# A change to a kernel

A Trainium2 kernel in Tile. Each change is traced through the code before it is run; then its result is given, and at the end why.

## The reference

~~~python
import math
import jax, jax.numpy as jnp
from jax import lax
import numpy as np
D_MODEL = 1024
BATCH = 1
SEQ = 512
DEPTH = 2
CHUNK = 64
Q_BLOCK = 128
EPS = 1e-6
ROPE_THETA = 10000.0
SB_HEAD_DIM = 64
SB_WIDTH = D_MODEL // 2
SB_HEADS = SB_WIDTH // SB_HEAD_DIM
DF_HEAD_DIM = 64
DF_WIDTH = D_MODEL - SB_WIDTH
DF_HEADS = DF_WIDTH // (2 * DF_HEAD_DIM)
MIX_WIDTH = SB_WIDTH + DF_WIDTH
PROJ_WIDTH = 3 * SB_WIDTH + 3 * DF_WIDTH
D_FF = 4 * D_MODEL
kernel_name = "hybrid_stickbreak_diffattn_sqrelu"
def rmsnorm(x, g):
    xf = x.astype(jnp.float32)
    y = xf * lax.rsqrt(jnp.mean(xf * xf, axis=-1, keepdims=True) + EPS) * g.astype(jnp.float32)
    return y.astype(x.dtype)
def rope(x, pos):
    d = x.shape[-1]
    inv = 1.0 / (ROPE_THETA ** (jnp.arange(0, d, 2, dtype=jnp.float32) / d))
    ang = pos.astype(jnp.float32)[:, None] * inv[None, :]
    ang = jnp.concatenate([ang, ang], axis=-1)
    shape = (1, x.shape[1]) + (1,) * (x.ndim - 3) + (d,)
    cos = jnp.cos(ang).reshape(shape)
    sin = jnp.sin(ang).reshape(shape)
    xf = x.astype(jnp.float32)
    x1, x2 = xf[..., : d // 2], xf[..., d // 2:]
    rot = jnp.concatenate([-x2, x1], axis=-1)
    return (xf * cos + rot * sin).astype(x.dtype)
def stick_breaking_attention(q, k, v):
    B, S, H, d = q.shape
    nb = S // Q_BLOCK
    scale = d ** -0.5
    kh = k.transpose(0, 2, 1, 3)
    vh = v.transpose(0, 2, 1, 3)
    qb = q.transpose(0, 2, 1, 3).reshape(B, H, nb, Q_BLOCK, d).transpose(2, 0, 1, 3, 4)
    kpos = jnp.arange(S)
    qpos = kpos.reshape(nb, Q_BLOCK)
    def block(args):
        qblk, qp = args
        z = jnp.einsum('bhqd,bhkd->bhqk', qblk, kh).astype(jnp.float32) * scale
        strict = kpos[None, :] < qp[:, None]
        log_beta = jax.nn.log_sigmoid(z)
        log_keep = jnp.where(strict, jax.nn.log_sigmoid(-z), 0.0)
        between = lax.cumsum(log_keep, axis=log_keep.ndim - 1, reverse=True) - log_keep
        w = jnp.where(strict, jnp.exp(log_beta + between), 0.0)
        return jnp.einsum('bhqk,bhkd->bhqd', w.astype(vh.dtype), vh)
    out = lax.map(block, (qb, qpos))
    return out.transpose(1, 0, 3, 2, 4).reshape(B, S, H * d)
def differential_attention(q, k, v, lam):
    B, S, H, _, d = q.shape
    dv = v.shape[-1]
    nb = S // Q_BLOCK
    scale = d ** -0.5
    kh = k.transpose(0, 2, 3, 1, 4)
    vh = v.transpose(0, 2, 1, 3)
    qb = q.transpose(0, 2, 3, 1, 4).reshape(B, H, 2, nb, Q_BLOCK, d).transpose(3, 0, 1, 2, 4, 5)
    kchunk = jnp.arange(S) // CHUNK
    qpos = jnp.arange(S).reshape(nb, Q_BLOCK)
    neg = jnp.finfo(jnp.float32).min
    def block(args):
        qblk, qp = args
        s = jnp.einsum('bhmqd,bhmkd->bhmqk', qblk, kh).astype(jnp.float32) * scale
        allowed = kchunk[None, :] <= (qp // CHUNK)[:, None]
        p = jax.nn.softmax(jnp.where(allowed, s, neg), axis=-1)
        attn = p[:, :, 0] - lam * p[:, :, 1]
        return jnp.einsum('bhqk,bhkd->bhqd', attn.astype(vh.dtype), vh)
    out = lax.map(block, (qb, qpos))
    return out.transpose(1, 0, 3, 2, 4).reshape(B, S, H, dv)
def setup_inputs(seed: int = 0) -> dict:
    key = jax.random.key(seed)
    ks = jax.random.split(key, 14)
    f32 = jnp.float32
    out_scale = (2.0 * DEPTH) ** -0.5
    x = jax.random.normal(ks[0], (BATCH, SEQ, D_MODEL), f32)
    w_in = jax.random.normal(ks[1], (DEPTH, D_MODEL, PROJ_WIDTH), f32) * D_MODEL ** -0.5
    w_o = jax.random.normal(ks[2], (DEPTH, MIX_WIDTH, D_MODEL), f32) * (MIX_WIDTH ** -0.5) * out_scale
    attn_norm = 1.0 + 0.02 * jax.random.normal(ks[3], (DEPTH, D_MODEL), f32)
    subln_norm = 1.0 + 0.02 * jax.random.normal(ks[4], (DEPTH, 2 * DF_HEAD_DIM), f32)
    lam_q1 = 0.1 * jax.random.normal(ks[5], (DEPTH, DF_HEAD_DIM), f32)
    lam_k1 = 0.1 * jax.random.normal(ks[6], (DEPTH, DF_HEAD_DIM), f32)
    lam_q2 = 0.1 * jax.random.normal(ks[7], (DEPTH, DF_HEAD_DIM), f32)
    lam_k2 = 0.1 * jax.random.normal(ks[8], (DEPTH, DF_HEAD_DIM), f32)
    mlp_norm = 1.0 + 0.02 * jax.random.normal(ks[9], (DEPTH, D_MODEL), f32)
    w_ff1 = jax.random.normal(ks[10], (DEPTH, D_MODEL, D_FF), f32) * D_MODEL ** -0.5
    w_ff2 = jax.random.normal(ks[11], (DEPTH, D_FF, D_MODEL), f32) * (D_FF ** -0.5) * out_scale
    final_norm = 1.0 + 0.02 * jax.random.normal(ks[12], (D_MODEL,), f32)
    return {"x": x, "w_in": w_in, "w_o": w_o, "attn_norm": attn_norm,
            "subln_norm": subln_norm, "lam_q1": lam_q1, "lam_k1": lam_k1,
            "lam_q2": lam_q2, "lam_k2": lam_k2, "mlp_norm": mlp_norm,
            "w_ff1": w_ff1, "w_ff2": w_ff2, "final_norm": final_norm}
def reference(x, w_in, w_o, attn_norm, subln_norm, lam_q1, lam_k1, lam_q2, lam_k2,
              mlp_norm, w_ff1, w_ff2, final_norm):
    B, S, _ = x.shape
    pos = jnp.arange(S)
    splits = np.cumsum([SB_WIDTH, SB_WIDTH, SB_WIDTH, DF_WIDTH, DF_WIDTH]).tolist()
    for l in range(DEPTH):
        h = rmsnorm(x, attn_norm[l])
        proj = jnp.einsum('bsd,de->bse', h, w_in[l])
        sb_q, sb_k, sb_v, df_q, df_k, df_v = jnp.split(proj, splits, axis=-1)
        sb_out = stick_breaking_attention(
            sb_q.reshape(B, S, SB_HEADS, SB_HEAD_DIM),
            sb_k.reshape(B, S, SB_HEADS, SB_HEAD_DIM),
            sb_v.reshape(B, S, SB_HEADS, SB_HEAD_DIM))
        lambda_init = 0.8 - 0.6 * math.exp(-0.3 * l)
        lam = (jnp.exp(jnp.sum(lam_q1[l].astype(jnp.float32) * lam_k1[l].astype(jnp.float32)))
               - jnp.exp(jnp.sum(lam_q2[l].astype(jnp.float32) * lam_k2[l].astype(jnp.float32)))
               + lambda_init)
        dq = rope(df_q.reshape(B, S, DF_HEADS, 2, DF_HEAD_DIM), pos)
        dk = rope(df_k.reshape(B, S, DF_HEADS, 2, DF_HEAD_DIM), pos)
        dvv = df_v.reshape(B, S, DF_HEADS, 2 * DF_HEAD_DIM)
        df_heads = differential_attention(dq, dk, dvv, lam)
        df_out = (rmsnorm(df_heads, subln_norm[l]) * (1.0 - lambda_init)).reshape(B, S, DF_WIDTH)
        mixed = jnp.concatenate([sb_out, df_out.astype(sb_out.dtype)], axis=-1)
        x = x + jnp.einsum('bse,ed->bsd', mixed, w_o[l])
        h = rmsnorm(x, mlp_norm[l])
        u = jnp.square(jax.nn.relu(jnp.einsum('bsd,df->bsf', h, w_ff1[l])))
        x = x + jnp.einsum('bsf,fd->bsd', u, w_ff2[l])
    return rmsnorm(x, final_norm)
_drawn_inputs = setup_inputs
def setup_inputs(seed=0):
    import zlib
    import numpy as np
    out = dict(_drawn_inputs(seed))
    spreads = {}
    factors = {'attn_norm': 4.3, 'subln_norm': 8.0, 'mlp_norm': 3.566, 'final_norm': 2.888}
    for name, (base, spread) in spreads.items():
        noise = np.random.default_rng([zlib.crc32(name.encode()), seed]).standard_normal(out[name].shape)
        drawn = base * np.exp(spread * noise) if base else spread * noise
        out[name] = __import__('jax').numpy.asarray(drawn.astype(out[name].dtype))
    for name, factor in factors.items():
        out[name] = (out[name] * factor).astype(out[name].dtype)
    return out
~~~

## The kernel

This version passes the check below. Parts that the changes do not touch are left out, as marked.

~~~python
import math
from contextlib import ExitStack
import concourse.bass as bass
import concourse.tile as tile
from concourse import mybir
from concourse.masks import make_identity
from concourse._compat import with_exitstack
F32 = mybir.dt.float32
F32R = mybir.dt.float32r
BF16 = mybir.dt.bfloat16
AF = mybir.ActivationFunctionType
ALU = mybir.AluOpType
AX = mybir.AxisListType
PSUM = bass.MemoryType.PSUM
P = 128
S = 512
D = 1024
L = 2
FF = 4096
KC = D // P
FC = FF // P
GROUPS = 4
GP = FC // GROUPS // 2
EPS = 1e-6
SCALE = 0.125
NEG = -1.0e30
MMC = 0.000422
ORDER = ("d0", "w0", "d1", "d2", "d3", "w2", "s0", "u0", "s1", "s2", "s3", "u2")
LAG2, LAG3, KSB = 2, 3, 8
MTB = 1
TB = 6
WARM = 8
RA, RB = (24, 26), (32, 31)
MAN = ()
_CTX = {}
DLY_R, DLY_D, DLY_S, DLY_Q = 3.5, 10.2, 9.0, 6.0
TAIL, ATT, DENSE, CAP = 6.0, 53.0, 145.0, 0.1
FORMS = ("11", "x3", "x2", "21", "x1", "x4", "22")
FORMS2 = ("11", "x3", "21", "x2", "x1", "x4", "22")
SIDE = {"11": 0, "x4": 1, "21": 2, "x1": 3, "x3": 4, "x2": 5, "22": 6}
HOME = {"11": 0, "x1": 0, "x3": 1, "x2": 1, "x4": 1, "22": 2, "21": 2}
CHAIN = {"11": "X", "x2": "X", "x1": "X", "22": "X", "x3": "V", "x4": "V", "21": "Y"}
SUMS = {"11": (1, 0), "x3": (0, 1), "x2": (0, 0), "21": (1, 0), "x1": (0, 1), "x4": (0, 0), "22": (1, 1)}
QUADS = ("11", "12", "22", "21")
SBQ, SBK, SBV, DFQ, DFK, DFV = (i * 512 for i in range(6))
def _unit_list():
    units = []
    def qk(l, cq, ck, b):
        units.append(("p", l, cq + b * P))
        units.append(("p", l, ck + b * P))
    for l in range(L):
        for item in ORDER:
# ... lines 53 to 58 left out
            else:
                for half in range(2):
                    units.append(("v", l, (SBV if item[0] == "u" else DFV) + b * P, half))
        for half in (1, 0):
            for j in range(4):
                units.append(("o", l, half, j))
        for g in range(GROUPS):
            if g == 0:
                units.extend(("1", l, f) for f in range(2 * GP))
            else:
                units.extend(("s", l, g, j, form) for j in range(2) for form in FORMS)
            for form in FORMS2:
                for c in range(GP // 2):
                    units.append(("f", l, g, form, c))
    return units
_UNITS = _unit_list()
_INDEX = {u: i for i, u in enumerate(_UNITS)}
_RING = [i for i, u in enumerate(_UNITS) if u[0] not in "fs"]
_SLOT = {u: n for n, u in enumerate(_RING)}
_QUAD = [(l, g, q, c) for l in range(L) for g in range(GROUPS) for c in range(GP // 2) for q in QUADS]
_FIRST = [(l, g, j, q) for l in range(L) for g in range(1, GROUPS) for j in range(2) for q in QUADS]
class _Weights:
    def __init__(self, nc, dram, rawp, splp):
        self.nc, self.dram, self.rawp = nc, dram, rawp
        self.loaded = self.split = self.used = self.turn = 0
        self.raw, self.tiles, self.home, self.then = {}, {}, {}, {}
        self.depth = 3
        self.limit = len(_RING) // L
        self.eager = False
        self.pools = [splp]
        self.owner = {}
        self.rest_of = {}
    def load(self, n):
        while self.loaded < min(n, self.limit):
            i = _RING[self.loaded]
            t = self.rawp.tile([P, 1024], F32, tag="raw", name=f"raw{i}")
            self.nc.sync.dma_start(t, self.dram[self.loaded])
            self.raw[i] = t
            self.loaded += 1
    def round(self, o, src):
        if self.eager:
            return self.nc.vector.tensor_copy(o, src)
        return self.nc.scalar.activation(o, src, AF.Copy)
    def split_part(self, i, a, b):
# ... lines 103 to 105 left out
        if i not in self.tiles:
# ... lines 107 to 109 left out
            hi = self.pools[k // 2].tile([P, 1024], F32R, tag="whi", name=f"whi{i}")
            lo = self.pools[k // 2].tile([P, 1024], F32R, tag="wlo", name=f"wlo{i}")
# ... lines 112 to 115 left out
        self.last = h, nc.vector.tensor_tensor(
            out=lo[:, a:b], in0=raw[:, a:b], in1=hi[:, a:b].bitcast(F32), op=ALU.subtract)
    def spot(self, i):
        n = 2 * len(self.pools) if _UNITS[i][0] in "1fs" else 2
        return self.turn % n if self.turn < n else 0
# ... lines 121 to 135 left out
    def next(self, kind, alone=False):
        i = self.used
        assert _UNITS[i][0] in kind
        self.used += 1
        if i > 0 and not alone:
            self.do_split(i + 2 * len(self.pools), i)
        return self.tiles.pop(i)
@with_exitstack
def trunk(ctx, tc, opened, xT, w, w2, w1, gfin, lamv, cos, sin, out):
    nc = tc.nc
    cp = ctx.enter_context(tc.tile_pool(name="cp", bufs=1))
    wraw = ctx.enter_context(tc.tile_pool(name="wraw", bufs=3))
    wspl = ctx.enter_context(tc.tile_pool(name="wspl", bufs=2))
    ps = ctx.enter_context(tc.tile_pool(name="ps", bufs=2, space=PSUM))
    dp = ctx.enter_context(tc.tile_pool(name="dp", bufs=1, space=bass.MemoryType.DRAM))
    banks = {"t": 2, "mm": 2, "s": 3, "o": 1}
    turn = [0]
    ring = [0]
    def bank(tag, name):
        if tag == "any":
            tag = ("mm", "s", "s", "mm", "s")[turn[0] % 5]
            turn[0] += 1
        ring[0] += tag == "s"
        return ps.tile([P, 512], F32, tag=tag, name=name, bufs=banks[tag])
    if MAN:
        ctx.enter_context(tc.manual_schedule(engines={getattr(mybir.EngineType, e) for e in MAN}))
    W = _Weights(nc, w, wraw, wspl)
    cp.tile([P, 32], F32, tag="lead", name="lead")
    begin = cp.tile([P, 192], F32, tag="begin", name="begin")
    g_all, W.first = begin[:, 0:64], begin[:, 64:192]
    x = cp.tile([P, KC, S], F32, tag="x", name="x")
    h_hi = cp.tile([P, KC, S], F32R, tag="h_hi", name="h_hi")
    h_lo = cp.tile([P, KC, S], F32R, tag="h_lo", name="h_lo")
    norms = cp.tile([P, 2, S], F32, tag="norms", name="norms")
    ssq, rbc = norms[:, 0, :], norms[:, 1, :]
    waves = cp.tile([P, 2, S], F32, tag="waves", name="waves")
    cos_t, sin_t = waves[:, 0, :], waves[:, 1, :]
    edge = cp.tile([P, S], F32, tag="edge", name="edge")
    ident = edge[:, 384:512]
    lam_sm = cp.tile([P, L, 2], F32, tag="lamsm", name="lam_sm")
    lam_ex = cp.tile([P, L, 2], F32, tag="lamex", name="lam_ex")
    raws = [wraw.tile([P, 1024], F32, tag="raw", name=f"raw{i}") for i in range(2)]
# ... lines 178 to 188 left out
    mhalf = cp.tile([P, 4], F32, tag="mhalf", name="mhalf")
    nc.vector.memset(mhalf, -0.5)
    nc.gpsimd.memset(edge[:, 0:384], 0.0)
    prime = cp.tile([P, 1], F32, tag="prime", name="prime")
# ... lines 193 to 197 left out
    def gcol(which, l, c):
        i = {"attn": l * 8, "mlp": 16 + l * 8, "final": 32, "sub": 40 + l}[which] + c
        return g_all[:, i : i + 1]
    nlam = cp.tile([P, L], F32, tag="nlam", name="nlam")
    gsub = cp.tile([P, L], F32, tag="gsub", name="gsub")
    rcol = cp.tile([P, 4], F32, tag="rcol", name="rcol")
    ms = cp.tile([P, 4], F32, tag="ms", name="ms")
    mean = cp.tile([P, 4], F32, tag="mean", name="mean")
    r2 = cp.tile([P, 4], F32, tag="r2", name="r2")
    fin = cp.tile([P, 24], F32, tag="fin", name="fin")
    cp.tile([P, 24], F32, tag="trail", name="trail")
    def split(hi, lo, src):
        a = nc.scalar.activation(hi, src, AF.Copy)
        nc.vector.tensor_tensor(out=lo, in0=src, in1=hi.bitcast(F32), op=ALU.subtract)
        return a
    def split_less(hi, lo, src):
        a = nc.scalar.activation(hi, src, AF.Copy, scale=-1.0)
        nc.vector.scalar_tensor_tensor(
            out=lo, in0=src, scalar=-1.0, in1=hi.bitcast(F32), op0=ALU.mult, op1=ALU.subtract)
        return a
    def make_h(c, g):
        a = nc.scalar.activation(h_hi[:, c, :], x[:, c, :], AF.Copy, scale=g)
        return a, nc.vector.scalar_tensor_tensor(
            out=h_lo[:, c, :], in0=x[:, c, :], scalar=g, in1=h_hi[:, c, :].bitcast(F32),
            op0=ALU.mult, op1=ALU.subtract)
    def add_sq(c, first, sqt, eng=nc.gpsimd):
        if first:
            return nc.scalar.activation(ssq, x[:, c, :], AF.Square), None
        sq = sqt("sq")
        s = nc.scalar.activation(sq, x[:, c, :], AF.Square)
        return s, eng.tensor_tensor(out=ssq, in0=ssq, in1=sq, op=ALU.add)
    def behind(a, b):
        tc.add_manual_dep(a.ins, b.ins.name, mybir.DependencyInfo(
            mybir.DependencyClass.NoSync, mybir.DependencyReason.DATA), reason="order")
# ... lines 232 to 245 left out
    def rms_square(src, name):
        pt = bank("t", "rs_" + name)
        for j in range(4):
            nc.tensor.transpose(pt[:, j * P : (j + 1) * P], src[:, j * P : (j + 1) * P], ident)
        nc.vector.tensor_reduce(out=mean, in_=pt.rearrange("p (j f) -> p j f", j=4), axis=AX.X, op=ALU.add)
        nc.vector.tensor_scalar(out=mean, in0=mean, scalar1=1.0 / D, scalar2=EPS, op0=ALU.mult, op1=ALU.add)
        nc.vector.reciprocal(r2, mean)
    def rms_b(bc, name, col, tag="t"):
        pt = bank(tag, "rb_" + name)
        for j in range(4):
            nc.tensor.transpose(pt[:, j * P : (j + 1) * P], col[:, j : j + 1].to_broadcast([P, P]), ident)
        nc.scalar.copy(bc, pt)
    def three(pt, a, b, first, last, goes_on=False):
        ah, al = a
        bh, bl = b
        nc.tensor.matmul(pt, ah, bh, start=first, stop=False, skip_group_check=goes_on)
        nc.tensor.matmul(pt, ah, bl, start=False, stop=False, skip_group_check=goes_on)
        nc.tensor.matmul(pt, al, bh, start=False, stop=last, skip_group_check=goes_on)
    def hpair(c):
        return h_hi[:, c, :], h_lo[:, c, :]
    def wpair(u, c, n=P):
        return u[0][:, c * n : (c + 1) * n], u[1][:, c * n : (c + 1) * n]
    def block(name, tag="mm"):
        pt = bank(tag, name)
        u = W.next("px" if name[0] == "p" else "1")
        for c in range(KC):
            three(pt, wpair(u, c), hpair(c), c == 0, c == KC - 1)
            yield pt if c == KC - 1 else None
    def constants(a2):
        nc.sync.dma_start(cos_t, cos)
        nc.sync.dma_start(sin_t, sin)
        lam_in = a2.tile([P, L * 4 * 64], F32, tag="t", name="lam_in", bufs=TB)
        nc.sync.dma_start(lam_in, lamv.partition_broadcast(P))
        lam4 = lam_in.rearrange("p (l j d) -> p l j d", l=L, j=4)
        lam_pr = a2.tile([P, L, 2, 128], F32, tag="t", name="lam_pr", bufs=TB)[:, :, :, 0:64]
# ... lines 281 to 291 left out
    for l in range(L):
        with ExitStack() as actx:
            am = actx.enter_context(tc.tile_pool(name=f"am{l}", bufs=1))
            ap_ = actx.enter_context(tc.tile_pool(name=f"at{l}", bufs=1))
            a2 = actx.enter_context(tc.tile_pool(name=f"a2{l}", bufs=2))
            a3 = actx.enter_context(tc.tile_pool(name=f"a3{l}", bufs=2))
            md_hi = am.tile([P, 4, S], F32R, tag="mdh", name=f"mdh{l}")
            md_lo = ap_.tile([P, 4, S], F32R, tag="mdl", name=f"mdl{l}")
            vs = ap_.tile([P, 4, 8, P], F32R, tag="vs", name=f"vs{l}")
            vd_hi = ap_.tile([P, 4, 512], F32R, tag="vdh", name=f"vdh{l}")
            vd_lo = ap_.tile([P, 4, 512], F32R, tag="vdl", name=f"vdl{l}")
            ms_hi, ms_lo = vd_hi, vd_lo
            xh, xl = (ap_.tile([P, 896], F32R, tag=f"x{n}", name=f"x{n}{l}") for n in "hl")
            zh, zl = (ap_.tile([P, 512], F32R, tag=f"z{n}", name=f"z{n}{l}") for n in "hl")
            nc.gpsimd.memset(zh[:, 0:128].bitcast(F32), 0.0)
            nc.gpsimd.memset(zl[:, 0:128].bitcast(F32), 0.0)
            def tt(name):
                return a2.tile([P, S], F32, tag="t", name=name, bufs=TB)
            def parts(name):
                return a2.tile([P, 2, 2, S], F32R, tag="hl", name=name)
# ... lines 312 to 402 left out
            def defer(delay, fn):
                later.append((clock[0] + delay, fn))
                later.sort(key=lambda e: e[0])
            def stack_tiles(kind, b, which):
                nm = f"{l}{kind}{b}{which}"
                out = [a2.tile([P, 2, S], F32R, tag="st" + which, name="st" + nm)]
                if which == "k":
                    out.append(a2.tile([P, 2, S], F32R, tag="kl", name="kl" + nm))
                stacks[(kind, b, which)] = out
                return out
            def move(dst, src):
                nc.sync.dma_start(dst.bitcast(F32), src.bitcast(F32))
# ... lines 415 to 423 left out
                def stack():
                    st = stack_tiles(kind, b, which)
                    for m in range(2):
                        r = slice(64 * m, 64 * m + 64)
                        if which == "q":
                            move(st[0][:, m, :], hl[r, :, :])
                        else:
                            for half in range(2):
                                move(st[half][:, m, :], hl[r, half, :].unsqueeze(1).to_broadcast([64, 2, S]))
# ... lines 433 to 463 left out
            def scores(pt, st, m, i):
                wd = P * (i + 1)
                wp = max(wd, 256)
                q = st["q"][0]
                k, kl = st["k"]
                qs = slice(i * P, (i + 1) * P)
                nc.tensor.matmul(pt[:, 0:wp], q[:, m, qs], k[:, m, 0:wp], start=True, stop=False)
                nc.tensor.matmul(pt[:, 0:wp], q[:, m, qs], kl[:, m, 0:wp], start=False, stop=True)
            def s1_sb(u):
# ... lines 473 to 475 left out
                for i in (2 * half, 2 * half + 1):
# ... lines 477 to 480 left out
                    keep = a2.tile([P, S], F32, tag="ks", name="keep" + nm, bufs=KSB)
                    sig = a2.tile([P, S], F32, tag="ks", name="sig" + nm, bufs=KSB)
                    C = a3.tile([P, S + 1], F32, tag="C", name="C" + nm)
# ... lines 484 to 492 left out
            def s1_df(u):
# ... lines 494 to 496 left out
                if half == 0:
                    tops[b] = a3.tile([P, 4], F32, tag="top", name=f"top{l}{b}", bufs=3)
                top = tops[b]
                for i in (2 * half, 2 * half + 1):
                    wd = P * (i + 1)
                    nm = f"{l}d{b}{i}"
                    sm = a3.tile([P, 5], F32, tag="sm", name="sm" + nm, bufs=4)
# ... lines 504 to 506 left out
                    for m in range(2):
                        pt = bank("s", f"S{nm}{m}") if both is None else both[:, 256 * m : 256 * m + 256]
                        scores(pt, st, m, i)
                        p = a2.tile([P, S], F32, tag="ks", name=f"p{nm}{m}", bufs=KSB)
# ... lines 511 to 539 left out
            def table(fn, last):
                a = nc.scalar.activation(prime, mhalf[:, 0:1], fn)
                behind(a, last)
# ... lines 543 to 560 left out
            def s3(u, parts_):
# ... lines 562 to 584 left out
                if half == 1:
                    o = heads.pop(key)
                    if kind == "s":
                        if m == 0:
                            heads[("mt", b)] = a2.tile([P, S], F32, tag="mt", name=f"mt{l}{b}", bufs=MTB)
# ... lines 590 to 595 left out
                    else:
                        os_ = a2.tile([P, S], F32, tag="mt", name=f"os{l}{b}", bufs=MTB)
# ... lines 598 to 600 left out
                        rc = a3.tile([P, 4], F32, tag="rc", name=f"rc{l}{b}")
# ... lines 602 to 613 left out
            def ok(key):
                return ready.get(key, 1e9) <= clock[0]
            late = []
            def start_norm():
                b, os_, sqo, rc = late[0]
                floor = a3.tile([P, 4], F32, tag="floor", name=f"floor{l}{b}")
                nc.vector.scalar_tensor_tensor(
                    out=floor, in0=tops[b], scalar=EPS, in1=tops[b], op0=ALU.mult, op1=ALU.mult)
                rms_a(sqo, 1.0 / P, rc, f"d{l}{b}", floor)
                return 0.43
            def finish():
                b, os_, _, rc = late.pop(0)
                rb = tt(f"rb{l}{b}")
                rms_b(rb, f"d{l}{b}", rc, "s")
                nc.gpsimd.tensor_mul(os_, os_, rb)
                split(md_hi[:, b, :], md_lo[:, b, :], os_)
                return 0.43
            def behind_scores(i, stage):
                n = len(units)
                u = units[i - LAG3] if 0 <= i - LAG3 < n else None
                if u and u["half"] == 1:
                    yield from values(u, (0, 1))
                also = {1: start_norm, 2: finish}.get(stage)
                if 0 <= i - LAG2 < n:
                    yield from s2(units[i - LAG2], also)
                elif also:
                    yield also()
                if u:
                    yield from values(u, (2, 3) if u["half"] else (0,))
            def values(u, parts_):
                while not ok(("v" + u["kind"], u["b"])):
                    yield 0
                yield from s3(u, parts_)
# ... lines 647 to 705 left out
                def walk(name, kind, b, which):
                    tag = "s" if step in (16, 32) else "mm"
                    if kind in "wu":
                        for _ in values_of(kind, b, ("s", "s") if step == 16 else ("mm", "mm")):
                            yield None
                    else:
                        yield from block(name, tag)
# ... lines 713 to 759 left out
        with ExitStack() as fctx:
            fe = fctx.enter_context(tc.tile_pool(name=f"fe{l}", bufs=1))
            fp = fctx.enter_context(tc.tile_pool(name=f"ff{l}", bufs=1))
            f2 = fctx.enter_context(tc.tile_pool(name=f"f2{l}", bufs=2))
            last = l == L - 1
            y = {q: (fe if q == (0, 0) else fp).tile([P, 2, 512], F32, tag=f"y{q[0]}{q[1]}", name=f"y{q[0]}{q[1]}_{l}")
                 for q in ((0, 0), (1, 0), (0, 1), (1, 1))}
            def quad(g, q, c):
                return w2[((l * GROUPS + g) * GP // 2 + c) * len(QUADS) + QUADS.index(q)]
            kept = {(k, c): fp.tile([P, 1024], F32, tag=f"q{k}{c}", name=f"q{k}{c}_{l}")
                    for k in range(3) for c in range(GP // 2) if (k, c) != (2, 1)}
            kept[(2, 1)] = waves.rearrange("p a t -> p (a t)")
            sides = [[fp.tile([P, 7, 2, 256], F32R, tag=f"A{n}{j}", name=f"A{n}{j}_{l}") for n in "hl"] for j in range(2)]
            hx = [fp.tile([P, 3, 4, 256], F32R, tag=f"hx{n}", name=f"hx{n}_{l}") for n in "hl"]
            def fetch(g, form, c):
                t = W.raw[_INDEX[("f", l, g, form, c)]] = kept[(HOME[form], c)]
                nc.sync.dma_start(t, quad(g, "12" if form == "x3" else form, c))
                if form == "x3":
                    nc.gpsimd.dma_start(t, quad(g, "22", c), accum_op=ALU.add)
            def grow(g, form, q, c):
                t = W.raw[_INDEX[("f", l, g, form, c)]] = kept[(HOME[form], c)]
                if q == form:
                    nc.sync.dma_start(t, quad(g, q, c))
                else:
                    nc.gpsimd.dma_start(t, quad(g, q, c), accum_op=ALU.add)
            def on_chip(g, c):
                t = W.raw[_INDEX[("f", l, g, "x4", c)]] = kept[(1, c)]
                nc.vector.tensor_tensor(out=t, in0=t, in1=kept[(2, c)], op=ALU.add)
            def then(unit, fn, *args):
                W.then.setdefault(_INDEX[unit], []).append(lambda: fn(*args))
            groups = [(g, j) for g in range(1, GROUPS) for j in range(2)]
            spots = {"d": kept[(2, 1)], "e": norms.rearrange("p a t -> p (a t)")}
            serves = {"a": ("11", "x2"), "b": ("x1",), "c": ("22",), "d": ("21", "x4"), "e": ("x3",)}
            def bring(n, role):
                if n == len(groups):
                    return
                if role not in spots:
                    spots[role] = wraw.tile([P, 1024], F32, tag="raw", name=f"first_{role}{l}")
                g, j = groups[n]
                quads = {"a": ("11",), "b": ("12",), "c": ("22",), "d": ("21",), "e": ("12", "22")}[role]
                for q in quads:
                    at = w1[_FIRST.index((l, g, j, q))]
                    if q == quads[0]:
                        nc.sync.dma_start(spots[role], at)
                    else:
                        nc.gpsimd.dma_start(spots[role], at, accum_op=ALU.add)
                for form in serves[role]:
                    W.raw[_INDEX[("s", l, g, j, form)]] = spots[role]
            def add(to, by):
                nc.vector.tensor_tensor(out=spots[to], in0=spots[to], in1=spots[by], op=ALU.add)
            def skip():
                W.turn = (W.turn + 1) % 4
            def let_load():
                W.limit += len(_RING) // L if not last else 0
                W.load(W.loaded + W.depth)
            for k in (1, 2):
                then(("1", l, k), skip)
            for k, role in ((5, "a"), (6, "b"), (7, "c")):
                then(("1", l, k), bring, 0, role)
            then(("f", l, 0, "x2", 1), bring, 0, "e")
            for n, (g, j) in enumerate(groups):
                then(("s", l, g, j, "x3"), add, "b", "a")
                then(("s", l, g, j, "x3"), add, "a", "e")
                then(("s", l, g, j, "x3"), bring, n + 1, "e")
                then(("s", l, g, j, "21"), add, "d", "a")
                then(("s", l, g, j, "21"), bring, n + 1, "a")
                then(("s", l, g, j, "x1"), bring, n + 1, "b")
                then(("s", l, g, j, "22"), bring, n + 1, "c")
                if j == 0:
                    then(("f", l, g - 1, "22", 1), bring, n, "d")
# ... lines 830 to 836 left out
            for g in range(GROUPS):
                for c in range(GP // 2):
                    then(("f", l, g, "11", c), grow, g, "x1", "12", c)
                    then(("f", l, g, "x3", c), grow, g, "x2", "11", c)
                    then(("f", l, g, "x2", c), on_chip, g, c)
                    then(("f", l, g, "x2", c), grow, g, "22", "22", c)
                    if g + 1 < GROUPS:
                        then(("f", l, g, "x1", c), fetch, g + 1, "11", c)
                        then(("f", l, g, "x4", c), fetch, g + 1, "x3", c)
                        if c == 0:
                            then(("f", l, g, "22", c), fetch, g + 1, "21", c)
            for c in range(GP // 2):
                fetch(0, "11", c)
            W.pools.append(f2)
            if not last:
                park = dp.tile([KC, P, S], F32, tag="park", name="park")
                for c in range(KC):
                    nc.sync.dma_start(park[c], x[:, c, :])
            def tt2(out, a, b, op):
                return nc.vector.tensor_tensor(out=out, in0=a, in1=b, op=op)
            def evict_whole(pt, k):
                pair, which = k // 2, k % 2
                F = spots["de"[pair % 2]].rearrange("p (a t) -> p a t", a=4)
                hi, lo = (e[:, :, pair % 2, :] for e in sides[pair // 2])
                t = F[:, 2 * which : 2 * which + 2, :].rearrange("p a t -> p (a t)")
                nc.scalar.activation(t, pt, AF.Relu)
                nc.scalar.activation(t, t, AF.Square)
                if which == 0:
                    split(hi[:, 0, :], lo[:, 0, :], F[:, 1, :])
                    return
                split(hi[:, 1:3, :], lo[:, 1:3, :], F[:, 2:4, :])
                tt2(F[:, 1, :], F[:, 1, :], F[:, 0, :], ALU.subtract)
                tt2(F[:, 0, :], F[:, 2, :], F[:, 0, :], ALU.subtract)
                tt2(F[:, 2, :], F[:, 2, :], F[:, 1, :], ALU.add)
                tt2(F[:, 3, :], F[:, 2, :], F[:, 3, :], ALU.subtract)
                split(hi[:, 3:5, :], lo[:, 3:5, :], F[:, 0:2, :])
                split_less(hi[:, 5, :], lo[:, 5, :], F[:, 2, :])
                split(hi[:, 6, :], lo[:, 6, :], F[:, 3, :])
            ta, tb_, tc_ = (kept[k].rearrange("p (a t) -> p a t", a=4) for k in ((1, 0), (1, 1), (2, 0)))
            early, late_ = slice(0, 256), slice(256, 512)
            h_forms = {"11": [e[:, 0:4, late_] for e in (h_hi, h_lo)], "x4": [e[:, 4:8, early] for e in (h_hi, h_lo)],
                       "21": [e[:, 4:8, late_] for e in (h_hi, h_lo)], "x1": [e[:, 0:4, early] for e in (h_hi, h_lo)],
                       "x3": [e[:, 0] for e in hx], "x2": [e[:, 1] for e in hx], "22": [e[:, 2] for e in hx]}
            def scaled(out, c0, half, other, op):
                for c in range(4):
                    nc.vector.scalar_tensor_tensor(
                        out=out[:, c, :], in0=x[:, c0 + c, half], scalar=gcol("mlp", l, c0 + c), in1=other[:, c, :],
                        op0=ALU.mult, op1=op)
            def h_form(k):
                if k == 1:
                    for c in range(4):
                        nc.scalar.activation(ta[:, c, :], x[:, c, early], AF.Copy, scale=gcol("mlp", l, c))
                    scaled(tb_, 0, late_, ta, ALU.subtract)
                elif k == 2:
                    scaled(tc_, 4, early, ta, ALU.subtract)
                    split(*h_forms["x3"], tb_)
                elif k == 3:
                    scaled(ta, 0, late_, tc_, ALU.add)
                elif k == 4:
                    scaled(tb_, 4, late_, ta, ALU.subtract)
                    split_less(*h_forms["x2"], ta)
                elif k == 5:
                    split_less(*h_forms["22"], tb_)
                elif k == 6:
                    for c in range(GP // 2):
                        fetch(0, "x3", c)
                elif k == 7:
                    split(*h_forms["x1"], tc_)
                    for c in range(GP // 2):
                        fetch(0, "21", c)
            def temp(k, name):
                if k == 3:
                    return bank("o", name)
                while ring[0] % 3 != k:
                    bank("s", "skip")
                return bank("s", name)
            def chunk(j, k):
                return x[:, ((4, 5, 6, 7), (4, 5, 0, 1))[j][k], :]
            def quad_group(g, j, banks_):
                nm = f"{l}{g}{j}"
                X, V, Y = (temp(k, f"{n}{nm}") for k, n in zip(banks_, "XVY"))
                sx, v3 = x[:, 2, :], x[:, 3, :]
                F = [chunk(j, k) for k in range(4)]
                both = x[:, 4:8, :].rearrange("p (a b) t -> p a b t", b=2)[:, :, 0, :]
                if j:
                    both = x.rearrange("p (a b) t -> p a b t", b=4)[:, :, 0, :]
                hi, lo = ([e[:, k, :, :].rearrange("p a t -> p (a t)") for k in range(7)] for e in sides[j])
                for form in FORMS:
                    u = W.next("s")
                    to = {"x3": V, "x4": V, "21": Y}.get(form, X)
                    h = h_forms[form]
                    for pr in range(2):
                        for c in range(4):
                            at = 512 * pr + P * c
                            three(to[:, 256 * pr : 256 * pr + 256], (u[0][:, at : at + P], u[1][:, at : at + P]),
                                  (h[0][:, c, :], h[1][:, c, :]),
                                  form in ("11", "x3") and pr == c == 0, pr == 1 and c == 3, True)
                    if form == "11":
                        nc.scalar.copy(Y, X)
                    elif form == "x3":
                        nc.scalar.copy(v3, V)
                    elif form == "x2":
                        nc.scalar.copy(sx, X)
                    elif form == "21":
                        nc.scalar.activation(F[1], Y, AF.Relu)
                        nc.scalar.activation(F[1], F[1], AF.Square)
                        split(hi[0], lo[0], F[1])
                    elif form == "x1":
                        nc.vector.scalar_tensor_tensor(
                            out=F[2], in0=X, scalar=-1.0, in1=v3, op0=ALU.mult, op1=ALU.subtract)
                    elif form == "x4":
                        tt2(F[0], V, sx, ALU.add)
                        nc.scalar.activation(both, both, AF.Relu)
                        nc.scalar.activation(both, both, AF.Square)
                        split(hi[1], lo[1], F[2])
                        tt2(F[1], F[1], F[0], ALU.subtract)
                        tt2(F[0], F[2], F[0], ALU.subtract)
                        tt2(F[2], F[2], F[1], ALU.add)
                        split(sides[j][0][:, 3:5, :, :].rearrange("p k a t -> p (k a t)"),
                              sides[j][1][:, 3:5, :, :].rearrange("p k a t -> p (k a t)"),
                              x[:, 4:6, :].rearrange("p c t -> p (c t)"))
                    else:
                        nc.scalar.activation(F[3], X, AF.Relu, scale=-1.0)
                        nc.scalar.activation(F[3], F[3], AF.Square)
                    if j and form in ("11", "x3", "x2"):
                        rest_of_forms(0, {"11": "21", "x3": "x2", "x2": "22"}[form])
            def rest_of_forms(j, form):
                F = [chunk(j, k) for k in range(4)]
                hi, lo = ([e[:, k, :, :].rearrange("p a t -> p (a t)") for k in range(7)] for e in sides[j])
                if form == "21":
                    split(hi[2], lo[2], F[3])
                elif form == "x2":
                    split_less(hi[5], lo[5], F[2])
                elif form == "22":
                    tt2(F[3], F[2], F[3], ALU.subtract)
                    split(hi[6], lo[6], F[3])
            fresh = set() if last else set(y)
            def place(tb, j):
                return y[(tb // 2, j)][:, tb % 2, :]
            def gather(quad, banks_, rs=(0, 1)):
                steps = []
                for r in rs:
                    tb = 2 * quad[0] + r
                    o, by = place(tb, quad[1]), r2[:, tb : tb + 1]
                    if quad in fresh:
                        steps.append(nc.scalar.activation(o, banks_[r], AF.Copy, scale=by))
                    else:
                        steps.append(nc.vector.scalar_tensor_tensor(
                            out=o, in0=banks_[r], scalar=by, in1=o, op0=ALU.mult, op1=ALU.add))
                if 1 in rs:
                    fresh.discard(quad)
                return steps
            def forth(tb, j):
                pt = bank("t", f"xT{tb}{j}")
                for k in range(4):
                    nc.tensor.transpose(pt[:, k * P : (k + 1) * P], x[:, 4 * j + k, tb * P : (tb + 1) * P], ident)
                nc.scalar.activation(place(tb, j), pt, AF.Copy, scale=-1.0 if j else 1.0)
            columns, rests = {}, []
            def back(c):
                pt = bank("t", f"yT{l}{c}")
                for tb in range(4):
                    nc.tensor.transpose(pt[:, tb * P : (tb + 1) * P], place(tb, c // 4)[:, c % 4 * P : (c % 4 + 1) * P], ident)
                columns[c] = nc.vector.tensor_tensor(
                    out=x[:, c, :], in0=x[:, c, :], in1=pt, op=ALU.add if c < 4 else ALU.subtract)
                return make_h(c, gcol("attn", l + 1, c))
            def square(tb, j):
                return nc.scalar.activation(
                    ft(f"junk{tb}{j}"), place(tb, j), AF.Square, accum_out=fin[:, 4 * tb + 4 + j : 4 * tb + 5 + j])
# ... lines 1005 to 1018 left out
            def store_last(bank_):
                o = place(3, 1)
                done = store(3, 0, True)
                for n in range(2):
                    cols = slice(256 * n, 256 * n + 256)
                    nc.vector.scalar_tensor_tensor(
                        out=o[:, cols], in0=bank_[:, 0:256] if n else o[:, cols],
                        scalar=fin[:, 19:20], in1=x[:, 0, 0:256] if n else gf[1][:, cols], op0=ALU.mult, op1=ALU.mult)
                    nc.sync.dma_start(out[3, :, 512 + 256 * n : 768 + 256 * n], o[:, cols])
                return done
            def root(tb):
                m = [fin[:, 4 * tb + 4 + n : 4 * tb + 5 + n] for n in range(4)]
                s = nc.vector.tensor_scalar(
                    out=m[2], in0=m[0], scalar1=m[1], scalar2=D * EPS, op0=ALU.add, op1=ALU.add)
                nc.gpsimd.tensor_tensor(out=m[3], in0=m[2], in1=mhalf[:, 0:1], op=ALU.pow)
                return s
            def weigh(tb, j):
                o = place(tb, j)
                return nc.vector.tensor_mul(o, o, gf[j])
            def store(tb, j, weighed):
                o = place(tb, j)
                r = fin[:, 4 * tb + 7 : 4 * tb + 8]
                if weighed:
                    done = nc.scalar.activation(o, o, AF.Copy, scale=r)
                else:
                    done = nc.vector.scalar_tensor_tensor(
                        out=o, in0=o, scalar=r, in1=gf[j], op0=ALU.mult, op1=ALU.mult)
                (nc.scalar if (tb, j) == (3, 0) else nc.sync).dma_start(out[tb, :, 512 * j : 512 * j + 512], o)
                return done
            def in_order(*steps):
                for p, q in zip(steps[1:], steps):
                    behind(p, q)
            gf = [x[:, 2, :], x[:, 3, :]]
            def ft(name):
                n = turn[0] = turn[0] + 1
                return x[:, 4 + n % 4, :]
            for g in range(GROUPS):
                end = g == GROUPS - 1
                turn[0] = 0
                if g:
                    p_, q_, r_, s_ = r_, s_, p_, q_
                    quad_group(g, 0, (p_, q_, r_))
                    quad_group(g, 1, (s_, r_, q_))
                    rest_of_forms(1, "21")
                else:
                    for k in range(2 * GP):
                        for n, pt in enumerate(block(f"f{l}_{g}_{k}", "any")):
                            if (k, n) == (1, 0):
                                rms_square(ssq, f"m{l}")
                        evict_whole(pt, k)
                        h_form(k)
                        if last and k > 3:
                            for tb in (2 * (k % 2), 2 * (k % 2) + 1):
                                forth(tb, 1 - k // 6)
                    p_, q_, r_, s_ = ring[0] % 3, 3, (ring[0] + 1) % 3, (ring[0] + 2) % 3
                    held_on = {"Y": [bank("t", f"Y{l}{r}") for r in range(2)], "V": [bank("mm", f"V{l}{r}") for r in range(2)]}
                chains = {"X": [temp(k, f"X{l}{g}{k}") for k in (p_, q_)], **held_on}
                for form in FORMS2:
                    total, to = SUMS[form], chains[CHAIN[form]]
                    opens = form == "11" or g == 0 and form in ("x3", "21")
                    if form == "x4" and not end:
                        to = [temp(k, f"W{l}{g}{k}") for k in (r_, s_)]
                        opens = True
                    work = [(c, i, r, 0) for c in range(GP // 2) for i in range(2) for r in range(2)]
# ... lines 1083 to 1096 left out
                    for n, (c, i, r, part) in enumerate(work):
# ... lines 1098 to 1109 left out
                        if tail and last and n == 3:
# ... lines 1111 to 1115 left out
                            first.append(root(2))
                        if end and not last and form == "22" and n % 2:
                            h = back(n // 2)
                            rests.append(h[1])
                            halfway = h
                    if tail:
                        break
                    if end or form not in ("x3", "21"):
                        came = gather(total, to)
                    if g and form in ("11", "x3"):
                        rest_of_forms(1, "x2" if form == "11" else "22")
                    if end and not last and form in ("21", "x2"):
                        for c in range(4 * (form == "x2"), 4 * (form == "x2") + 4):
                            nc.sync.dma_start(x[:, c, :], park[c])
                    if end and last and form == "x3":
                        for c in range(2):
                            nc.sync.dma_start(gf[c], gfin[512 * c : 512 * c + 512].partition_broadcast(P))
                    if end and last and form == "x2":
                        in_order(
                            W.last[0], nc.scalar.activation(gf[0], gf[0], AF.Copy, scale=math.sqrt(D)),
# ... lines 1136 to 1190 left out
        for pair in range(2):
# ... lines 1192 to 1214 left out
def kernel(**inputs):
# ... lines 1216 to 1223 left out
    for name, a in laid.items():
        arrays[f"in_{name}"] = a
        args.append(nc.dram_tensor(f"in_{name}", a.shape, _mybir.dt.from_np(a.dtype), kind="ExternalInput").ap())
    args.append(nc.dram_tensor("out_xT", (4, P, D), F32, kind="ExternalOutput").ap())
# ... lines 1228 to 1232 left out
~~~

## The check

Each version is built for the chip and then run in the instruction-level simulator with its race detector on. The run must end, and the outputs must be finite and agree with the reference within bounds. A version can fail by a data race, a semaphore race, a deadlock, NaN or inf, wrong values, a read of memory that it has not written, or a refusal by the build. The simulator fills memory that was never written with NaN and refuses most reads of bytes that still belong to an earlier tile. Tile gives a tile its slot at its first write; tiles of one tag take their slots in the order in which the code first writes them, while other ready work may be reordered; a deadlock over slots is found when the kernel is built.

## Change 1, to the kernel above

~~~diff
--- before.py
+++ after.py
@@ -64,9 +64,8 @@
                 units.append(("o", l, half, j))
         for g in range(GROUPS):
             if g == 0:
-                units.extend(("1", l, f) for f in range(2 * GP))
-            else:
-                units.extend(("s", l, g, j, form) for j in range(2) for form in FORMS)
+                units.extend(("1", l, f) for f in range(GP))
+            units.extend(("s", l, g, j, form) for j in range(g == 0, 2) for form in FORMS)
             for form in FORMS2:
                 for c in range(GP // 2):
                     units.append(("f", l, g, form, c))
@@ -76,7 +75,7 @@
 _RING = [i for i, u in enumerate(_UNITS) if u[0] not in "fs"]
 _SLOT = {u: n for n, u in enumerate(_RING)}
 _QUAD = [(l, g, q, c) for l in range(L) for g in range(GROUPS) for c in range(GP // 2) for q in QUADS]
-_FIRST = [(l, g, j, q) for l in range(L) for g in range(1, GROUPS) for j in range(2) for q in QUADS]
+_FIRST = [(l, g, j, q) for l in range(L) for g in range(GROUPS) for j in range(g == 0, 2) for q in QUADS]
 class _Weights:
     def __init__(self, nc, dram, rawp, splp):
         self.nc, self.dram, self.rawp = nc, dram, rawp
@@ -787,7 +786,7 @@
                 nc.vector.tensor_tensor(out=t, in0=t, in1=kept[(2, c)], op=ALU.add)
             def then(unit, fn, *args):
                 W.then.setdefault(_INDEX[unit], []).append(lambda: fn(*args))
-            groups = [(g, j) for g in range(1, GROUPS) for j in range(2)]
+            groups = [(g, j) for g in range(GROUPS) for j in range(g == 0, 2)]
             spots = {"d": kept[(2, 1)], "e": norms.rearrange("p a t -> p (a t)")}
             serves = {"a": ("11", "x2"), "b": ("x1",), "c": ("22",), "d": ("21", "x4"), "e": ("x3",)}
             def bring(n, role):
@@ -812,11 +811,11 @@
             def let_load():
                 W.limit += len(_RING) // L if not last else 0
                 W.load(W.loaded + W.depth)
-            for k in (1, 2):
+            bring(0, "d")
+            for k, role in ((1, "a"), (2, "b"), (3, "c")):
                 then(("1", l, k), skip)
-            for k, role in ((5, "a"), (6, "b"), (7, "c")):
                 then(("1", l, k), bring, 0, role)
-            then(("f", l, 0, "x2", 1), bring, 0, "e")
+            then(("1", l, 2), bring, 0, "e")
             for n, (g, j) in enumerate(groups):
                 then(("s", l, g, j, "x3"), add, "b", "a")
                 then(("s", l, g, j, "x3"), add, "a", "e")
@@ -845,8 +844,6 @@
                         then(("f", l, g, "x4", c), fetch, g + 1, "x3", c)
                         if c == 0:
                             then(("f", l, g, "22", c), fetch, g + 1, "21", c)
-            for c in range(GP // 2):
-                fetch(0, "11", c)
             W.pools.append(f2)
             if not last:
                 park = dp.tile([KC, P, S], F32, tag="park", name="park")
@@ -856,7 +853,7 @@
                 return nc.vector.tensor_tensor(out=out, in0=a, in1=b, op=op)
             def evict_whole(pt, k):
                 pair, which = k // 2, k % 2
-                F = spots["de"[pair % 2]].rearrange("p (a t) -> p a t", a=4)
+                F = kept[(0, pair)].rearrange("p (a t) -> p a t", a=4)
                 hi, lo = (e[:, :, pair % 2, :] for e in sides[pair // 2])
                 t = F[:, 2 * which : 2 * which + 2, :].rearrange("p a t -> p (a t)")
                 nc.scalar.activation(t, pt, AF.Relu)
@@ -883,27 +880,20 @@
                         out=out[:, c, :], in0=x[:, c0 + c, half], scalar=gcol("mlp", l, c0 + c), in1=other[:, c, :],
                         op0=ALU.mult, op1=op)
             def h_form(k):
-                if k == 1:
+                if k == 0:
                     for c in range(4):
                         nc.scalar.activation(ta[:, c, :], x[:, c, early], AF.Copy, scale=gcol("mlp", l, c))
                     scaled(tb_, 0, late_, ta, ALU.subtract)
+                    scaled(tc_, 4, early, ta, ALU.subtract)
+                elif k == 1:
+                    split(*h_forms["x3"], tb_)
+                    scaled(ta, 0, late_, tc_, ALU.add)
                 elif k == 2:
-                    scaled(tc_, 4, early, ta, ALU.subtract)
-                    split(*h_forms["x3"], tb_)
-                elif k == 3:
-                    scaled(ta, 0, late_, tc_, ALU.add)
-                elif k == 4:
                     scaled(tb_, 4, late_, ta, ALU.subtract)
                     split_less(*h_forms["x2"], ta)
-                elif k == 5:
+                else:
                     split_less(*h_forms["22"], tb_)
-                elif k == 6:
-                    for c in range(GP // 2):
-                        fetch(0, "x3", c)
-                elif k == 7:
                     split(*h_forms["x1"], tc_)
-                    for c in range(GP // 2):
-                        fetch(0, "21", c)
             def temp(k, name):
                 if k == 3:
                     return bank("o", name)
@@ -958,7 +948,15 @@
                     else:
                         nc.scalar.activation(F[3], X, AF.Relu, scale=-1.0)
                         nc.scalar.activation(F[3], F[3], AF.Square)
-                    if j and form in ("11", "x3", "x2"):
+                    if (g, j) == (0, 1):
+                        n = FORMS.index(form)
+                        if n < 2 and last:
+                            for tb in (2 * n, 2 * n + 1):
+                                forth(tb, 1)
+                        if n == 1:
+                            for f_, c in (("11", 0), ("11", 1), ("x3", 0), ("x3", 1), ("21", 0)):
+                                fetch(0, f_, c)
+                    elif j and form in ("11", "x3", "x2"):
                         rest_of_forms(0, {"11": "21", "x3": "x2", "x2": "22"}[form])
             def rest_of_forms(j, form):
                 F = [chunk(j, k) for k in range(4)]
@@ -1061,16 +1059,18 @@
                     quad_group(g, 1, (s_, r_, q_))
                     rest_of_forms(1, "21")
                 else:
-                    for k in range(2 * GP):
+                    for k in range(GP):
                         for n, pt in enumerate(block(f"f{l}_{g}_{k}", "any")):
                             if (k, n) == (1, 0):
                                 rms_square(ssq, f"m{l}")
                         evict_whole(pt, k)
                         h_form(k)
-                        if last and k > 3:
-                            for tb in (2 * (k % 2), 2 * (k % 2) + 1):
-                                forth(tb, 1 - k // 6)
-                    p_, q_, r_, s_ = ring[0] % 3, 3, (ring[0] + 1) % 3, (ring[0] + 2) % 3
+                        if last and k > 1:
+                            for tb in (2 * k - 4, 2 * k - 3):
+                                forth(tb, 0)
+                    p_, q_, r_, s_ = (ring[0] + 2) % 3, (ring[0] + 1) % 3, 3, ring[0] % 3
+                    quad_group(0, 1, (s_, r_, q_))
+                    rest_of_forms(1, "21")
                     held_on = {"Y": [bank("t", f"Y{l}{r}") for r in range(2)], "V": [bank("mm", f"V{l}{r}") for r in range(2)]}
                 chains = {"X": [temp(k, f"X{l}{g}{k}") for k in (p_, q_)], **held_on}
                 for form in FORMS2:
@@ -1122,7 +1122,7 @@
                         break
                     if end or form not in ("x3", "21"):
                         came = gather(total, to)
-                    if g and form in ("11", "x3"):
+                    if form in ("11", "x3"):
                         rest_of_forms(1, "x2" if form == "11" else "22")
                     if end and not last and form in ("21", "x2"):
                         for c in range(4 * (form == "x2"), 4 * (form == "x2") + 4):
~~~

### Trace

1. Hunks in order.
 - `_unit_list`: GP = 32//4//2 = 4, so each layer now has "1" units 0..3, then seven "s" units for (g, j) = (0, 1). The "f" units are unchanged.
 - `_FIRST` and `groups`: gain (0, 1) at the front, since `range(g == 0, 2)` is `range(1, 2)` for g = 0.
 - Start of the FFN: `bring(0, "d")` is immediate (`waves`). Skips and brings of a, b, c hang on "1" units 1, 2, 3, and `bring(0, "e")` (`norms`) hangs on unit 2. The opening fetch of "11" is removed.
 - `evict_whole`: scratch F moves from spots d/e to `kept[(0, pair)]`.
 - `h_form`: eight stages become four, and its fetches go.
 - `quad_group`: for (0, 1) it issues `forth(tb, 1)` and five fetches in place of `rest_of_forms(0, ...)`.
 - Main loop: four blocks, new bank letters, `quad_group(0, 1)`, `rest_of_forms(1, "21")`.
 - FFN2: `rest_of_forms(1, ...)` now also runs for g = 0.
 - `_layout`, `kernel`, `do_split`, `split_part`, `rest` and lines 830-836 are left out; nothing is guessed about their text.

2. Side tiles. k = 0..3 gives pair 0, 0, 1, 1 and `sides[0]`, so both 256-column halves of all seven forms are written. `sides[1]` gets indices 0, 1, 3, 4 in `quad_group(0, 1)`, 2 from `rest_of_forms(1, "21")`, and 5 and 6 after forms "11" and "x3", before FORMS2 reaches "x2" and "22". The relaxed `if form in ("11", "x3")` closes this.

3. `h_form` arithmetic. k = 0: ta, tb_, tc_. k = 1: x3 is split from tb_ and ta is rewritten. k = 2: tb_ is rewritten from ta, and x2 is split from ta. k = 3: "22" and "x1". This is the old dependency order, and "x3" is complete before its matmul. `kept[(0, *)]` is separate from ta, tb_ and tc_, which are `kept[(1, 0)]`, `(1, 1)` and `(2, 0)`. Closed.

4. Does `forth` read an x already used as scratch? On the last layer `forth(0..3, 0)` reads x chunks 0..3 during k = 2, 3, before `quad_group`. `forth(tb, 1)` reads chunks 4..7 after "11" and "x3". Up to then only `v3 = x[:, 3, :]` has been written; F[1] = chunk 5 is first written at "21". `h_form` stops reading x at k = 2. On layer 0 the park DMAs are traced before any of these writes. Closed.

5. PSUM. Four "any" banks are mm, s, s, mm. With R = ring, X takes s-slot R, V takes bank o, and Y takes R+1. The chains then take R+2 and, after a skip, R+1, whose Y was read at "21". W takes o and R, whose V and X were read at "x4" and "22". At most three s tiles live at once. `forth` finishes with its t tiles before `held_on` takes both. In g = 1 the letters become p = o, q = R, r = R+2, s = R+1, each gathered by then. No slot cycle follows.

6. Weight sources by unit number: "1" = 0..3, s "11" = 4, "x3" = 5, "x2" = 6, "21" = 7, "x1" = 8, "x4" = 9, "22" = 10, first f = 11. `next` calls `self.do_split(i + 2 * len(self.pools), i)`; after `W.pools.append(f2)` the target is i + 4. The old kernel fits an exclusive bound: at old unit 7 the look-ahead reached unit 10, f "x3" c0, fetched in `h_form(6)` just before. In the new code f "11" (11) is needed at `next` of unit 8, and its fetch follows "x3", unit 5. s "11" (4) is needed at `next` of unit 1 at the earliest, after a is brought. `fetch(0, "21", 1)` is no longer printed for g = 0; lines 830-836 may supply it for j = 1, which stays unknown.

7. Skips: the old count is 8 + 42 + 56 = 106 units plus 2 skips = 108; the new one is 4 + 49 + 56 = 109 plus 3 = 112. Both are 0 mod 4, so the next layer starts on the same spot. Closed.

8. `bring(0, "d")`: `waves` is `kept[(2, 1)]`, whose cosine and sine readers belong to attention, traced earlier. `evict_whole` no longer writes it. The DMA follows those readers by the tracked dependency. Closed.

9. `bring(0, "e")`: `spots["e"]` is `norms.rearrange(...)`, and `ssq, rbc = norms[:, 0, :], norms[:, 1, :]`. Is ssq still needed when this DMA is traced? Its reader is `rms_square(ssq, f"m{l}")` at `(k, n) == (1, 0)`, after `block` for k = 1 has run `W.next` and its first `three`. Formerly `norms` was first overwritten in `evict_whole(2)`, after that read.

10. When does the callback of ("1", l, 2) run? `then` callbacks refill a raw buffer once its unit is split: `then(("f", l, g, "11", c), grow, ...)` overwrites the raw of "11" to make "x1". At `next` of unit 0 the target is unit 4 exclusive, so unit 2 is split there. Even a callback delayed by one call runs in `next` of unit 1, still before the first yield of block 1. Only a delay to `next` of unit 2 would miss the read.

11. Run by hand: `next(0)` splits 1 and 2; after 2, the sync DMA writes quadrant "12" into all of `norms` and the gpsimd DMA adds "22". Then block 0, `evict_whole(0)`, `next(1)`, the first three matmuls, and `rms_square(ssq)`. Program order is write, then read. Tile therefore makes the transposes wait for the DMA and read weights as ssq. Nothing is unordered and every byte is written, so no race or unwritten read is reported.

12. Effect: `mean` becomes a sum of weights over D plus EPS, and `r2` its reciprocal. `gather` scales FFN2 products with `by = r2[:, tb : tb + 1]`, so the MLP term of each token is wrong by a large, token-dependent factor. A zero mean is improbable, so the values stay finite.

13. Forecast: the overwrite of `norms` is traced ahead of the only read of ssq under the look-ahead that `next` shows, on every schedule. The residual doubt is the unseen body of `do_split`, which might hold the callback back. The rest of the change closes, apart from left-out lines. Wrong values are expected.

Verdict before the run: it gives wrong values (chance of passing: 33 in 100).

### Result

The version produced NaN or inf.

~~~text
NonfiniteError: dt.float32@y10_1_8522_set:[[1024, 128], [1, 512]]_acted has 102 nonfinite elements, 0.1556396484375%
~~~

## Trying a fix

Steps 9 to 12 found it. `y10_1` is the layer-1 tile read with `[1, 512]` rows; its 102 nonfinite values (0.1556% of 65536) fit, most likely, `AF.Square` in `square` overflowing where a near-zero `mean` made `r2` huge. Bring role "e" after `rms_square`.

~~~diff
--- before.py
+++ after.py
@@ -816,5 +816,4 @@
                 then(("1", l, k), skip)
                 then(("1", l, k), bring, 0, role)
-            then(("1", l, 2), bring, 0, "e")
             for n, (g, j) in enumerate(groups):
                 then(("s", l, g, j, "x3"), add, "b", "a")
@@ -1064,4 +1063,5 @@
                             if (k, n) == (1, 0):
                                 rms_square(ssq, f"m{l}")
+                                bring(0, "e")
                         evict_whole(pt, k)
                         h_form(k)
~~~

The transposes of `ssq` are now traced before the DMA into `norms`, so Tile makes the DMA wait for them. Unit 5, form "x3", is first split at `next` of unit 3, after this `bring`, so its raw buffer is registered in time. No tile or space is added. The remaining risk is a value error hidden so far, in the new group (0, 1) or in the left-out lines; the printed order of its forms gives no sign of one. Chance of passing: 80 in 100.

The patched version passed the check.

The pass bears out that refilling `norms` ahead of `rms_square` was the fault; it does not show which instruction made the first nonfinite value, and the patched version was not run on a chip. The patch cures the fault and keeps the change, moving only the call that brings role "e" to a later place in the code. By the same reading a call straight after `evict_whole(pt, k)` for k = 1 should also do, but that was not run. That unit 5 is split at `next` of unit 3 rests on the unseen `do_split`.

## Why change 1 failed

The deciding rule is that a buffer may be refilled only after the last read of its old contents has been traced; the aliasing `ssq, rbc = norms[:, 0, :], norms[:, 1, :]` and the place of `rms_square` in the code supply it. Tile keeps the traced order and cannot tell that the read wants the older value. Before the change, block 1 read `ssq` ahead of every refill. A chip would compute from the same wrong bytes.

The trace in hindsight. Steps 9 to 11 reached the cause; step 12 took the wrong last turn: "A zero mean is improbable, so the values stay finite." It assumed that only an exact zero could give a nonfinite value and followed the factor through one `gather` only. The printed code carries it further: x leaves layer 0 inflated, `scaled` builds the forms of the MLP input from x times gain, `evict_whole` and `quad_group` apply `AF.Square`, `gather` multiplies by `r2` again, and `square` squares `y` once more. Carrying a size through both layers, with 512 chances of a near-zero mean in each, would have shown that fp32 overflow was a live outcome. Step 13 then ranked wrong values without that sum. The recount of units and skips in step 7 holds. The patched version passed, so no second fault showed.

To carry over. When a refill is moved ahead of the last read of an aliased statistic, follow the wrong scale through every later square and layer before calling the outcome finite; fp32 overflow needs no division by zero.
